# A change to a kernel

A Trainium2 kernel in raw Bass. Each change is traced through the code before it is run; then its result is given, and at the end why.

## The inputs

From the reference program:

~~~python
D_MODEL = 1024
BATCH = 1
SEQ = 512
DEPTH = 1
GLA_HEADS = 4
GLA_DK = 128
GLA_DV = 256
GLA_GATE_RANK = 16
GLA_TAU = 16.0
GLA_CHUNK = 64
NSA_HEADS = 8
NSA_GROUPS = 2
NSA_REP = NSA_HEADS // NSA_GROUPS
NSA_DH = 64
NSA_CMP_LEN = 32
NSA_CMP_STRIDE = 16
NSA_SLC_LEN = 64
NSA_N_SEL = 16
NSA_WINDOW = 512
NSA_Q_BLOCK = 128
D_FF = 2816
RMS_EPS = 1e-6
NEG = -1e30
GLA_QK_W = GLA_HEADS * GLA_DK
GLA_V_W = GLA_HEADS * GLA_DV
NSA_Q_W = NSA_HEADS * NSA_DH
NSA_KV_W = NSA_GROUPS * NSA_DH
NSA_GATE_W = NSA_HEADS * 3
IN_SPLITS = (GLA_QK_W, GLA_QK_W, GLA_V_W, GLA_V_W, GLA_GATE_RANK,
             NSA_Q_W, NSA_KV_W, NSA_KV_W, NSA_KV_W, NSA_KV_W, NSA_KV_W, NSA_KV_W,
             NSA_GATE_W, D_MODEL, D_MODEL)
IN_WIDTH = 4 * GLA_QK_W // 2 + 2 * GLA_V_W + GLA_GATE_RANK + NSA_Q_W + 6 * NSA_KV_W + NSA_GATE_W + 2 * D_MODEL
GRID_W = 64
D_MIX = D_MODEL
D_CONV = D_MIX // 2
D_ATTN = D_MIX - D_CONV
HEAD_DIM = 64
N_HEADS = D_ATTN // HEAD_DIM
CONV_WIDTH = 31
def setup_inputs(seed=0):
    out = dict(first_inputs(seed))
    for name, value in second_inputs(seed + 1).items():
        if name != "x":
            out[name + "_2"] = value
    return out
def setup_inputs(seed=0):
    import zlib
    import numpy as np
    out = dict(_drawn_inputs(seed))
    spreads = {}
    factors = {'nsa_cmp_pe_k': 8.0,
     'norm1_g_2': 8.0,
     'q_norm_g_2': 8.0,
     'k_norm_g_2': 8.0,
     'rpb_2': 8.0,
     'dw_bias_2': 20.001,
     'conv_ln_g_2': 29.197,
     'conv_ln_b_2': 31.276,
     'norm2_g_2': 5.865}
    for name, (base, spread) in spreads.items():
        noise = np.random.default_rng([zlib.crc32(name.encode()), seed]).standard_normal(out[name].shape)
        drawn = base * np.exp(spread * noise) if base else spread * noise
        out[name] = jnp.asarray(drawn.astype(out[name].dtype))
    for name, factor in factors.items():
        out[name] = (out[name] * factor).astype(out[name].dtype)
    return out
~~~

## The kernel

This version passes the check below. Parts that the changes do not touch are left out, as marked.

~~~python
import functools
from contextlib import ExitStack
import numpy as np
import concourse.bass as bass
from concourse import mybir
ALU = mybir.AluOpType
ACT = mybir.ActivationFunctionType
F32 = mybir.dt.float32
F32R = mybir.dt.float32r
I32 = mybir.dt.int32
AX = mybir.AxisListType
P = 128
S = 512
TT = S // P
D = 1024
KD = D // P
# ... lines 17 to 22 left out
NH, NG, DH = 8, 2, 64
NR = NH // NG
CL, CST = 32, 16
NCMP = (S - CL) // CST + 1
NCP = 32
GATE_ROW = 32
GW, GR, NAC = 64, 8, 16
NACH = 16
QC = 16
KC = 32
# ... lines 33 to 70 left out
PH, NCHUNK, NTILE, NBLOCK = plan()
# ... lines 72 to 75 left out
FIRST_SLOT = (8, 13, 18, 23)
STEP_AT = {FIRST_SLOT[s // TT] + s % TT: s for s in range(4 * TT)}
SUMS_AT, SPREAD_AT, VALUES_AT = {6: 0, 11: 1, 16: 2, 19: 3}, {7: 0, 12: 1, 17: 2}, {10: 0, 15: 1, 18: 2}
OUT_AT = {14: 0, 19: 1, 24: 2}
OUT2 = ([(t, k) for k in (4, 5, 0, 1, 2, 3, 6) for t in range(4)] + [(t, k) for t in (4, 5) for k in range(4)]
        + [(t, 7) for t in range(4)] + [(t, k) for t in (4, 5) for k in range(4, 8)]
# ... lines 82 to 87 stand in the diff
           ("g_norm1", KD), ("g_norm2", KD), ("b_alpha", GH), ("gla_g", DV // P),
           ("dw_bias", 4), ("ln_g", 4), ("ln_b", 4), ("dw", 4 * TAPS), ("qn_g", 1), ("kn_g", 1),
           ("pe_k", CL), ("pe_v", CL), ("eps", 1)]
# ... lines 91 to 95 left out
CT_COLS = [("ident", P), ("ones", P), ("sel", KD * NACH), ("reset", S), ("causal64", P), ("bias0", S), ("bias1", S),
# ... lines 97 to 136 left out
def two_blocks_kernel(nc, A):
    with ExitStack() as ctx:
# ... lines 139 to 141 left out
        def sem(name):
            if name not in sems:
                sems[name] = ctx.enter_context(nc.semaphore(name))
            return sems[name]
# ... lines 146 to 156 left out
        sq = sb("sq", [P, 2, S])
# ... lines 158 to 174 left out
        hid = sb("hid", [P, 2, NCMP], F32, sc1)
# ... lines 176 to 180 left out
        with ExitStack() as early:
            kin_ = sb("kin", [P, 2, CL, NCMP], F32, early)
            w1k = sb("w1k", [P, CL, DH], F32, early)
            w1v = sb("w1v", [P, CL, DH], F32, early)
        kin = [kin_[:, i] for i in range(2)]
        with ExitStack() as gla:
            bT = sb("bT", [P, GH, S], F32, gla)
# ... lines 188 to 238 left out
        def columns_first(a):
            return a.rearrange("p (c r) -> p r c", r=GR)
        def by_column(a):
            return a.rearrange("p (r c) -> p c r", r=GR)
        def rows_first(a):
            return a.rearrange("p (r c) -> p r c", r=GR)
        B = [ctx.enter_context(nc.psum_tensor(f"bank{i}", [P, S], F32)) for i in range(8)]
# ... lines 246 to 254 left out
        ident, ones = cst("ident"), cst("ones")
        biasg = [cst("bias0"), cst("bias1")]
# ... lines 257 to 263 stand in the diff
        HEADS_OF_R = NG * sum(len(w) for w in WINDOWS)
# ... lines 265 to 291 left out
        M_DONE = (1, 2, 4, 5)
# ... lines 293 to 421 left out
        def _(act):
# ... lines 423 to 429 left out
            def ahead(p, j, it=0, last=False):
                if last and p.c0 + p.nc4 * (p.nt // 4 - 1) + j + 2 >= NCHUNK:
                    act.wait_ge(sem("chunk_done"), it * p.nc4 + (p.c0 + j + 1))
                    return
                s = (p.c0 + j) % 2
                n = (p.c0 + j) // 2 + 2
                act.wait_ge(sem(f"w_landed{s}"), it * (p.nc4 * 8) + 16 * n)
                act.wait_ge(sem("chunk_done"), it * p.nc4 + (p.c0 + j + 1))
                act.activation(wH[:, s, :], raw[:, s, :], ACT.Copy).then_inc(sem("w_hi"), 1)
            def ahead_beside(p, j, it, per):
                s = (p.c0 + j) % 2
                act.wait_ge(sem(f"w_landed{s}"), it * (per * 8) + 16 * ((p.c0 + j) // 2 + 2))
                act.wait_ge(sem("chunk_done"), it * per + (p.c0 + j + 1))
                act.activation(wH[:, s, :], raw[:, s, :], ACT.Copy).then_inc(sem("w_hi"), 1)
# ... lines 444 to 471 left out
            def square(n, src, it=0, wait=None):
# ... lines 473 to 476 left out
                act.activation(sq[:, n % 2, :], src(), ACT.Square).then_inc(sem("sq_ready"), 1)
# ... lines 478 to 521 left out
            def group(p, base, tiles=4):
                for q in range(tiles * p.nc4 // 4):
                    ahead(p, base * p.nc4 // 4 + q)
# ... lines 525 to 530 left out
            ahead(p, 1)
            rsqrt(1, B[4][:], D, (sem("sum_ready"), 1))
            ahead(p, 2)
            load_constants(0)
            ahead(p, 3)
            load_constants(1)
            for j in range(4):
                ahead(p, 4 + j)
                if j == 1:
                    load_constants(2)
                if j == 2:
                    act.dma_start(w1k[:], A["w1k"].rearrange("p (l o) -> p l o", o=DH)).then_inc(sem("small_landed"), 16)
                if j == 3:
                    act.dma_start(w1v[:], A["w1v"].rearrange("p (l o) -> p l o", o=DH)).then_inc(sem("small_landed"), 16)
                    load_compression()
            with act.Fori(2, 3) as it:
                for j in range(4):
                    ahead(p, j, it)
            act.wait_ge(sem("gate_T"), 1)
# ... lines 550 to 555 stand in the diff
            act.preload_act_table_set("natural_log_exp_and_others")
            def high_of_keys(br):
                for g, rows in enumerate(group_rows):
                    for half in (rows, group_rows[1 - g]):
                        act.activation(KX[br, g, 0][half], KSRC[br][rows], ACT.Copy).then_inc(sem("keys_hi"), 1)
            def log_gate(h):
# ... lines 562 to 565 left out
                act.activation(lnb, B[ALPHA_BANK[h]][:], ACT.Abs, bias=vec("b_alpha", h)).then_inc(sem("la_act"), 1)
                act.wait_ge(sem("la_act"), 3 * h + 1)
# ... lines 568 to 582 stand in the diff
            act.wait_ge(sem("bank_free"), NBANK + p.t0 + 24)
            act.wait_ge(sem("b_ready"), GH)
# ... lines 585 to 594 left out
            def head_of_gla(h):
# ... lines 596 to 598 left out
                ahead_beside(PH["r"], 0, h, 2)
                for e in range(2):
                    act.wait_ge(sem("gla_o"), h * 2 + (e + 1))
                    act.activation(sq[:, e, :], B[e][:], ACT.Square).then_inc(sem("gla_sq"), 1)
            def queries(r):
                for g, rows in enumerate(group_rows):
# ... lines 605 to 607 left out
            group(p, 26, 1)
            with act.Fori(0, GH - 1) as h:
                head_of_gla(h)
                ahead_beside(PH["r"], 1, h, 2)
# ... lines 612 to 617 stand in the diff
                for h in range(GH):
# ... lines 619 to 622 left out
                act.preload_act_table_set("exp_and_others")
            def tanh_of_r(n):
                act.wait_ge(sem("bank_free"), NBANK + PH["mgn"].t0)
# ... lines 626 to 628 left out
            def probabilities(r, j):
                k = r * (PER_R - 1) + j - 1
                done = maxima_before(r, j)
                for g in range(NG):
                    for u, (_, _, cols) in enumerate(windows(j)):
# ... lines 634 to 638 left out
            def over_sums(r, j):
                k = r * (PER_R - 1) + j - 1
                act.wait_ge(sem("nsa_gsc"), k + 1)
                for g in range(NG):
                    for u, (_, _, cols) in enumerate(windows(j)):
# ... lines 644 to 648 left out
            for s, (r, j) in enumerate(NSTEPS):
                if j == 0:
# ... lines 651 to 659 stand in the diff
                    over_sums(r, j)
                if (r, j) == (0, 0):
                    root_of_heads()
                for n in TANH_AT.get(s, ()):
# ... lines 664 to 670 left out
            for kt in range(KD):
                if kt == OG_ROOM:
                    act.wait_ge(sem("chunk_done"), PH["mgn"].c0 + 2 * KD)
                act.activation(aH[:, kt, :], pj[:, GRR + kt, :], ACT.Copy).then_inc(sem("og_hi"), 1)
            ahead_beside(PH["mgn"], 3, NR - 1, 4)
            heads_out(NR - 1)
            def gate(dst, tiles):
                act.wait_ge(sem("bank_free"), NBANK + PH["mgn"].t0 + tiles)
# ... lines 679 to 690 left out
            act.preload_act_table_set("natural_log_exp_and_others")
# ... lines 692 to 694 left out
            ahead(PH["gu1"], 0)
            high_of_x("h2", "g_ffn_pre", "res1", None, kts=range(4, 6))
            ahead(PH["gu1"], 1)
            high_of_x("h2", "g_ffn_pre", "res1", None, kts=range(6, KD))
            for kt in range(KD):
                square(2 * KD + kt, lambda: xT[:, kt, :])
                if kt == 1:
                    ahead(PH["gu1"], 2)
            def swiglu(p, before, norm, by_k=False):
                def silu(it, j):
                    act.wait_ge(sem("ff_gate"), it * 2 + (before + j + 1))
                    act.activation(sq[:, j, :], sq[:, j, :], ACT.Silu).then_inc(sem("ff_silu"), 1)
                def high_f(it, j):
                    act.wait_ge(sem("ff_f"), it * 2 + (before + j + 1))
                    act.activation(fH[:, bass.ds(it * 2 + j, 1), :], tmp[:, j, :].unsqueeze(1), ACT.Copy)\
                        .then_inc(sem("ff_fH"), 1)
                if by_k:
                    ahead(p, 3)
                    rsqrt(*norm)
                    act.preload_act_table_set("silu_and_others")
                    ahead(p, 0, 1)
                    silu(0, 0)
                    high_f(0, 0)
                    silu(0, 1)
                    ahead(p, 1, 1)
                    high_f(0, 1)
                    ahead(p, 2, 1)
                    silu(1, 0)
                    high_f(1, 0)
                    silu(1, 1)
                    ahead(p, 3, 1)
                    high_f(1, 1)
                else:
                    ahead(p, 0)
                    ahead(p, 1)
                    rsqrt(*norm)
                    ahead(p, 2)
# ... lines 732 to 734 left out
                    ahead(p, 3)
                    high_f(0, 1)
                with act.Fori(2 if by_k else 1, p.nt // 4) as it:
                    for j in range(2):
                        ahead(p, 2 * j, it)
                        silu(it, j)
                        ahead(p, 2 * j + 1, it)
                        high_f(it, j)
            swiglu(PH["gu1"], 0, (3, B[5][:], D, (sem("sum_ready"), 3), nr[:], B[4][:]), True)
# ... lines 744 to 755 left out
            def square_of_head(kind, pp):
# ... lines 757 to 760 left out
                act.activation(sq[:, "qk".index(kind), :], pk[:, slot_of(kind, pp), :], ACT.Square).then_inc(sem("qk_sq"), 1)
# ... lines 762 to 775 left out
            def probabilities(s):
                for hf in range(2):
                    act.wait_ge(sem("na_max"), 2 * s + hf + 1)
                    act.activation(p2[:, s % 3, hf, :], p2[:, s % 3, hf, :], ACT.Exp, scale=-1.0, bias=nm2[:, s, hf:hf + 1],
                                   accum_out=rs2[:, s, hf:hf + 1]).then_inc(sem("na_exp"), 1)
# ... lines 781 to 785 left out
            def values(pp, half):
                act.wait_ge(sem("na_VT"), 2 * pp + half + 1)
                if pp >= 2:
                    act.wait_ge(sem("na_pv"), TT * (pp - 1))
                act.activation(VS[:, pp % 2, 2 * half:2 * half + 2],
                               B[6 if pp < 3 else 4][:].rearrange("p (i v d) -> p i v d", i=2, v=2), ACT.Copy).then_inc(sem("na_VS"), 1)
# ... lines 792 to 851 left out
            def tanh_of_conv(j):
                act.wait_ge(sem("conv_x"), j + 1)
                act.activation(sq[:, j % 2, :], yT[:, j, :], ACT.Tanh, scale=0.5).then_inc(sem("conv_tanh"), 1)
# ... lines 855 to 905 left out
        def _(pe):
# ... lines 907 to 960 left out
            def total_with_last(used, bank):
# ... lines 962 to 964 left out
                token_sums(bank, sq[:, (used - 1) % 2, :], False, True).then_inc(sem("sum_ready"), 1)
# ... lines 966 to 973 left out
            def total(used, bank):
                pe.wait_ge(sem("sq_used"), used)
                pe.matmul(bank[:], ones, ssum[:], start=True, stop=True).then_inc(sem("sum_ready"), 1)
# ... lines 977 to 981 left out
            def group(g, tiles=4, **kw):
                tile_products(p, 0, 4 * g, tiles, aH, aL, **kw)
            pe.wait_ge(sem("bank_free"), NBANK)
            for k in range(KD):
# ... lines 986 to 1005 left out
                if k == 5:
                    pe.wait_ge(sem("ones_landed"), 16)
                    total(KD, B[4])
# ... lines 1009 to 1012 left out
            group(2)
# ... lines 1014 to 1018 left out
                mm.then_inc(sem(name), 1)
# ... lines 1020 to 1027 stand in the diff
                        pe.wait_ge(sem("w_lo"), q + 1)
                    for t in range(TT):
                        if k == 0:
                            pe.wait_ge(sem("bank_free"), p.t0 + 4 * g + t + 1)
                        bank, tokens = B[(p.t0 + 4 * g + t) % NBANK], slice(t * P, (t + 1) * P)
                        pe.matmul(bank[:], aH[:, k, tokens], wH[:, s, cols], start=(k == 0), stop=False)
                        pe.matmul(bank[:], aL[:, k, tokens], wH[:, s, cols], start=False, stop=False)
                        mm = pe.matmul(bank[:], aH[:, k, tokens], wL[:, s, cols], start=False, stop=(k == KD - 1))
                    if k % 2:
                        mm.then_inc(sem("chunk_done"), 1)
            values_by_token(3)
# ... lines 1039 to 1058 stand in the diff
            for g in range(NG):
                r = slice(g * DH, (g + 1) * DH)
                pe.matmul(B[6][r, 0:NCMP], w2k[r, :], hid[r, 0, :], start=True, stop=True)
                mm = pe.matmul(B[(7, 5)[g]][0:NCMP, 0:DH], hid[r, 1, :], w2v[r, :], start=True, stop=True)
            mm.then_inc(sem("cmp_kv"), 1)
            group(5)
# ... lines 1065 to 1067 left out
            group(6, 3)
            def head_of_gla(h, ago):
# ... lines 1070 to 1097 left out
                for e in range(2):
                    ec = slice(e * P, (e + 1) * P)
                    for t in range(TT):
                        pe.matmul(B[e][:, t * P:(t + 1) * P], vS[:, t, ec], attnT[:, t, :], start=True, stop=(t == 0),
                                  skip_group_check=True)
                        for c in (2 * t, 2 * t + 1):
                            if c:
                                cc = slice(c * CH, (c + 1) * CH)
                                mm = pe.matmul(B[e][:, cc], st[:, c - 1, ec], qe[:, cc], start=False, stop=True,
# ... lines 1107 to 1115 stand in the diff
            vv = (vsS, vwS)
            rows = [slice(g * DH, (g + 1) * DH) for g in range(NG)]
            done = [0]
            def gate_products(n):
                for u in range(done[0], done[0] + n):
                    mm = beside(PH["mgn"], u // (4 * KD), 4, MBANK, (u % (4 * KD),), 1)
# ... lines 1122 to 1124 left out
            def scores(s, r, j):
                if j == 0:
                    pe.wait_ge(sem("nsa_qlo"), (r + 1) * NG)
                if s == 0:
                    pe.wait_ge(sem("keys_c"), 8)
                    pe.wait_ge(sem("keys_lo"), 8)
                if r + j:
                    pe.wait_ge(sem("nsa_max"), maxima_before(r, j))
                if j == 0:
                    for g in range(NG):
                        for i in range(TT):
                            mm = pe.matmul(B[SBANK[g]][:, i * 2 * NCP:(i + 1) * 2 * NCP], qst[:, r % 2, g, i * P:(i + 1) * P],
                                           kcx[:, g, :], start=True, stop=True)
                        mm.then_inc(sem("nsa_s"), 1)
                    return
                for g in range(NG):
                    for br, i, cols in windows(j):
                        for part in range(2):
                            mm = pe.matmul(B[SBANK[g]][:, cols], qst[:, r % 2, g, i * P:(i + 1) * P],
                                           KX[br, g, part][:, 0:(i + 1) * P], start=(part == 0), stop=(part == 1))
                    mm.then_inc(sem("nsa_s"), 1)
# ... lines 1146 to 1162 left out
            def values(r, j):
                out = B[OBANK[r % 2]]
                pe.wait_ge(sem("nsa_pTS"), r * T_OF_R + 1 + j * NG)
                if j == 0:
                    if r >= 2:
                        pe.wait_ge(sem("nsa_out"), r - 1)
                    pe.matmul(out[:], vcS[:], pT[0:NG * NCP, 0, :], start=True, stop=False,
                              skip_group_check=True).then_inc(sem("nsa_pv"), 1)
                    return
                for n, (br, i, kt) in enumerate(key_blocks(j)):
                    for g in range(NG):
                        mm = pe.matmul(out[rows[g], i * P:(i + 1) * P], vv[br][:, kt, rows[g]], pT[:, g, n * P:(n + 1) * P],
                                       start=False, stop=(br == 1 and kt == i), skip_group_check=True)
                mm.then_inc(sem("nsa_pv"), 1)
            pe.wait_ge(sem("bank_free"), NBANK + PH["mgn"].t0)
# ... lines 1178 to 1204 left out
            p = PH["gu1"]
# ... lines 1206 to 1221 left out
            for t in range(4, 8):
                if t == 6:
                    pe.wait_ge(sem("bank_free"), NBANK + p.t0 + 1)
                tile_products(p, 0, t, 1, aH, aL, alone=B[gu1_bank(t)], idle=True,
                              after=(lambda k: total(3 * KD, B[5]) if k == 6 else None) if t == 4 else None)
            with pe.Fori(2, p.nt // 4) as it:
                tile_products(p, it, 0, 4, aH, aL)
            gemm(PH["dn1"], fH, fL, first=("ff_fL", 2))
            total_with_last(4 * KD, B[4])
# ... lines 1231 to 1234 left out
            def add_up(k):
                pe.wait_ge(sem("sq_ready"), 4 * KD + k + 1)
                pe.matmul(B[6][:], ones, sq[:, k % 2, :], start=(k == 0), stop=(k == KD - 1),
# ... lines 1238 to 1265 left out
            def value_turns(pp, half):
# ... lines 1267 to 1274 left out
                for i in (2 * half, 2 * half + 1):
                    for v in range(2):
                        k0 = KEY_BASE[i] * GR + v * P
                        mm = pe.transpose(bank[:, (i % 2 * 2 + v) * P:(i % 2 * 2 + v + 1) * P],
# ... lines 1279 to 1291 stand in the diff
                    if between and hf == 0:
                        between()
                        pe.wait_ge(sem("na_s"), 2 * s + 1)
            def turned(s):
# ... lines 1296 to 1301 left out
                for hf in range(2):
                    for v in range(2):
                        n = 2 * hf + v
                        mm = pe.transpose(B[4][:, n * P:(n + 1) * P], p2[:, s % 3, hf, v * P:(v + 1) * P], ident)
                mm.then_inc(sem("na_pT"), 1)
            def values(s):
                pp, i = s // TT, s % TT
                pe.wait_ge(sem("na_pTS"), s + 1)
                pe.wait_ge(sem("na_VS"), 2 * pp + 1 + i // 2)
                if i == 0:
                    pe.wait_ge(sem("na_lo"), pp)
                for v in range(2):
                    for hf in range(2):
                        n = 2 * hf + v
                        mm = pe.matmul(B[5][heads[hf], i * P:(i + 1) * P], VS[:, pp % 2, i, v, heads[hf]],
                                       pT2[:, s % 3, n * P:(n + 1) * P], start=(v == 0), stop=(v == 1), skip_group_check=True)
                mm.then_inc(sem("na_pv"), 1)
# ... lines 1319 to 1348 left out
            for t in range(2, NT2):
# ... lines 1350 to 1352 left out
                for k in range(KD):
                    if k == 1:
                        if t in STEP_AT:
                            scores(STEP_AT[t])
                        if t - 3 in STEP_AT:
                            values(STEP_AT[t - 3])
# ... lines 1359 to 1362 left out
                    if k == 4 and t == NT2 - 1:
                        pe.wait_ge(sem("ln_add"), 3)
                        pe.wait_ge(sem("conv_out"), 3)
                        pe.matmul(B[7][:], ones, ssum[:], start=True, stop=True).then_inc(sem("sum_ready"), 1)
                    if k == 2 and t in SPREAD_AT:
                        head_spread(SPREAD_AT[t], 0)
                    if k == 3 and t - 1 in STEP_AT:
                        turned(STEP_AT[t - 1])
                    if k == (4 if SUMS_AT.get(t) else 6) and t in SUMS_AT:
                        head_sums(SUMS_AT[t])
                    if k == 5 and t in SPREAD_AT:
                        head_spread(SPREAD_AT[t], 1)
                    mm = block_product(B[(p.t0 + t) % NBANK if t < 4 else t % 2], (p.c0 + t) % 2, k, aH[:, k, :], aL[:, k, :], k == 0, k == KD - 1)
                mm.then_inc(sem("chunk_done"), 1)
            p = PH["out2"]
# ... lines 1378 to 1387 stand in the diff
                    head_spread(3, slot - 20)
                if slot == 20 and b == 2:
                    pe.wait_ge(sem("sq_used"), 5 * KD + 4)
                    token_sums(B[7], ssum, True, True).then_inc(sem("sum_ready"), 1)
                if slot == 20 and b == 3:
                    spread_root(3, B[7])
                if slot == 22 and b == 3:
                    value_turns(3, 0)
                if slot == 23 and b == 2:
# ... lines 1397 to 1399 left out
                if t not in seen:
# ... lines 1401 to 1411 left out
                    if t == 5:
                        pe.wait_ge(sem("conv_val"), 4)
# ... lines 1414 to 1421 left out
                H, L = (aH[:, k, :], aL[:, k, :]) if k < 4 else (mH[:, k - 4, :], mL[:, k - 4, :])
# ... lines 1423 to 1429 stand in the diff
                else:
                    mm = product()
                seen.add(t)
                if n % CB == CB - 1:
                    mm.then_inc(sem("chunk_done"), 1)
                elif n in OUT2_ALONE:
                    mm.then_inc(sem("out2_tile"), 1)
                elif (t, k) == (7, 3):
                    mm.then_inc(sem("out2_conv"), 1)
            gemm(PH["gu2"], first="h4_lo", mid=lambda: total(5 * KD + 4 + KD, B[4]), turn=4)
            gemm(PH["dn2"], fH, fL, first=("ff_fL", KF + 2))
        @block.vector
        def _(dve):
# ... lines 1443 to 1445 left out
                ins.then_inc(sem("dve_link"), 1)
                dve.wait_ge(sem("dve_link"), chain[0])
# ... lines 1448 to 1461 left out
            def add_square(n, it=0):
                dve.wait_ge(sem("sq_ready"), it * 4 + (n + 1))
                dve.wait_ge(sem("sq_used"), it * 4 + n)
                dve.tensor_tensor(ssum[:], ssum[:], sq[:, n % 2, :], ALU.add).then_inc(sem("sq_used"), 1)
# ... lines 1466 to 1469 left out
            def token_root(n, bank, width, guess=root):
# ... lines 1471 to 1475 left out
                dve.scalar_tensor_tensor(root, root_t, 1.5, guess, ALU.add, ALU.mult).then_inc(sem("root_ready"), 1)
# ... lines 1477 to 1512 left out
            def add_first_squares(a, b):
                for n in range(a, b):
                    dve.wait_ge(sem("sq_ready"), n + 1)
                    dve.wait_ge(sem("sq_used"), n)
                    if n:
                        dve.tensor_tensor(ssum[:], ssum[:], B[6 + n % 2][:], ALU.add).then_inc(sem("sq_used"), 1)
# ... lines 1519 to 1531 left out
            def group(g, tiles=4, first=0):
                for t in range(4 * g + first, 4 * g + first + tiles):
                    dve.wait_ge(sem("chunk_done"), p.c0 + t + 1)
                    slot = t + IN1_FIRST if t < IN1_EARLY else t - IN1_EARLY
                    dve.tensor_tensor(pj[:, slot, :], B[(p.t0 + t) % NBANK][:], nr[:], ALU.mult)\
                        .then_inc(sem("bank_free"), 1)
# ... lines 1538 to 1541 left out
            for i, (tile, pe_name) in enumerate(((KCT, "pe_k"), (VCT, "pe_v"))):
                for a in range(CL // CST):
                    src = pj[:, tile, a * CST:a * CST + NCMP * CST].rearrange("p (n b) -> p b n", b=CST)
                    pos = pv[:, PV_AT[pe_name] + a * CST:PV_AT[pe_name] + (a + 1) * CST].unsqueeze(2)\
                        .to_broadcast([P, CST, NCMP])
                    dve.tensor_tensor(kin[i][:, a * CST:(a + 1) * CST, :], src, pos, ALU.add).then_inc(sem("kin_ready"), 1)
# ... lines 1548 to 1554 left out
            def values_by_token(g):
                dve.wait_ge(sem("chunk_done"), p.c0 + 4 * g + 4)
                for t in range(TT):
                    dve.tensor_scalar(v_by_token[:, t, (g - 3) * S:(g - 2) * S], B[(p.t0 + 4 * g + t) % NBANK][:], root[:, t:t + 1],
                                      None, ALU.mult).then_inc(sem("bank_free"), 1)
# ... lines 1560 to 1562 left out
                dve.wait_ge(sem("la_act"), 3 * h + 3)
# ... lines 1564 to 1586 left out
            dve.tensor_copy(kcT[:, 0:NCMP], B[6][:, 0:NCMP]).then_inc(sem("cmp_out"), 1)
# ... lines 1588 to 1624 left out
            group(6, 1, 2)
            dve.wait_ge(sem("bank_free"), NBANK + PH["r"].t0)
            dve.wait_ge(sem("attn_zero"), 1)
            def head_of_gla(h):
# ... lines 1629 to 1633 left out
                for c in range(NCH - 1):
# ... lines 1635 to 1638 left out
                    else:
                        dve.wait_ge(sem("gla_st"), h * (NCH - 1) + c)
# ... lines 1641 to 1646 stand in the diff
                gate_tile(h, 1)
                dve.wait_ge(sem("gla_ms"), h + 1)
                dve.tensor_scalar(bT[:, bass.ds(h, 1), :], B[4][:], 1.0 / DV, EPS, ALU.mult, ALU.add)\
# ... lines 1650 to 1655 left out
            def low_of_queries(r):
                for g, rows in enumerate(group_rows):
                    dve.wait_ge(sem("nsa_qhi"), r * NG + g + 1)
                    dve.scalar_tensor_tensor(qst[group_rows[1 - g], r % 2, g, :], pj[rows, NQ + r, :], DH ** -0.5 * 2.0 ** r,
                                             qst[rows, r % 2, g, :].bitcast(F32), ALU.mult, ALU.subtract).then_inc(sem("nsa_qlo"), 1)
# ... lines 1661 to 1665 left out
            def compressed(r):
                for g in range(NG):
# ... lines 1668 to 1671 left out
                    dve.tensor_tensor(scS[:, :, g, :], parts[:, 0], biasc[:, :, g, :], ALU.add).then_inc(sem("cmp_half"), 1)
                    dve.wait_ge(sem("cmp_half"), r * NG + g + 1)
                    dve.tensor_tensor(scS[:, :, g, :], parts[:, 1], scS[:, :, g, :], ALU.add).then_inc(sem("nsa_max"), 1)
# ... lines 1675 to 1679 left out
            def compressed_over_sums(r):
                dve.wait_ge(sem("cmp_exp"), r + 1)
                dve.tensor_reduce(csum[:], scS[:], AX.X, ALU.add).then_inc(sem("cmp_dve"), 1)
# ... lines 1683 to 1759 left out
            def add_gated(t):
# ... lines 1761 to 1764 left out
                dve.tensor_tensor(mix_bank(t), mix_bank(t), sg[:, t, :], ALU.add).then_inc(sem("pn_mix"), 1)
# ... lines 1766 to 1775 left out
            def residual_and_low(src, gain, name, use, next_gain, spread, lows_last=False):
                dve.wait_ge(sem("root_spread"), spread)
                for kt in range(KD):
# ... lines 1779 to 1781 left out
                    dve.tensor_tensor(xT[:, kt, :], xT[:, kt, :], tmp[:, kt % 2, :], ALU.add).then_inc(sem(name), 1)
# ... lines 1783 to 1792 left out
            def swiglu_pair(p, before, it, j, gate_bank, up_bank, gate_done, up_done):
                dve.wait_ge(sem("chunk_done"), it * 4 + (p.c0 + gate_done))
                dve.wait_ge(sem("ff_fL"), it * 2 + (before + j + 1))
                dve.tensor_tensor(sq[:, j, :], gate_bank[:], nr[:], ALU.mult).then_inc(sem("bank_free"), 1)
# ... lines 1797 to 1802 left out
                dve.tensor_tensor(tmp[:, j, :], tmp[:, j, :], sq[:, j, :], ALU.mult).then_inc(sem("ff_f"), 1)
# ... lines 1804 to 1827 left out
            def out_of_psum(t):
# ... lines 1829 to 1840 left out
                dve.tensor_tensor(dst.rearrange("p (c r) -> p c r", r=GR), by_column(bank),
                                  nrc[:].rearrange("p (c r) -> p c r", r=GR), ALU.mult).then_inc(sem("bank_free"), 1)
# ... lines 1843 to 1847 left out
            def taps(n):
                for _ in range(n):
# ... lines 1850 to 1852 left out
                    if u == 0:
# ... lines 1854 to 1856 left out
                        dve.tensor_scalar(B[7][:], up[:, c, 0:S], pv[:, w:w + 1], vec("dw_bias", c), ALU.mult, ALU.add)\
                            .then_inc(sem("conv_step"), 1)
                    else:
                        dve.wait_ge(sem("conv_step"), steps[0])
                        dve.scalar_tensor_tensor(B[7][:], up[:, c, u:u + S], pv[:, w + u:w + u + 1], B[7][:],
                                                 ALU.mult, ALU.add).then_inc(sem("conv_step"), 1)
                    steps[0] += 1
            def masked_max(s):
                pp, i = s // TT, s % TT
                if s == 0:
                    dve.wait_ge(sem("bias_landed"), 16 * 6)
# ... lines 1868 to 1876 stand in the diff
            def over_sums(s):
# ... lines 1878 to 1884 left out
            def head_roots(pp):
                r, x, t = hroot, hroot_x, hroot_t
                dve.wait_ge(sem("qk_ln"), pp + 1)
                link(dve.tensor_scalar(x, B[6][:, 0:4 * TT], 1.0 / DH, EPS, ALU.mult, ALU.add))
# ... lines 1889 to 1891 left out
                dve.scalar_tensor_tensor(r, t, 1.5, r, ALU.add, ALU.mult).then_inc(sem("qk_root"), 1)
            def normed(pp, of):
                dve.wait_ge(sem("qk_spread"), 2 * pp + of + 1)
                a = pk[:, slot_of("qk"[of], pp), :]
                dve.scalar_tensor_tensor(a, a, vec(("qn_g", "kn_g")[of]), B[6 if pp < 3 else 4][:], ALU.mult, ALU.mult)\
                    .then_inc(sem("qk_normed"), 1)
# ... lines 1898 to 1901 left out
            for t in range(1, NT2):
                out_of_psum(t - 1)
                if t == 3:
                    link(dve.tensor_copy(nrc[:].rearrange("p (c r) -> p c r", r=GR), by_column(nr[:])))
                if t in OUT_AT and t < NT2 - 1:
                    low_out(OUT_AT[t])
                left = TAPS_AT.get(t, 0)
# ... lines 1909 to 1914 left out
                if t in STEP_AT:
                    masked_max(STEP_AT[t])
                if t in SPREAD_AT:
                    normed(SPREAD_AT[t], 0)
                taps(left // 2)
                left -= left // 2
                if t - 1 in STEP_AT:
                    copied(STEP_AT[t - 1])
                if t in STEP_AT:
                    over_sums(STEP_AT[t])
                if t == 15:
                    dve.wait_ge(sem("conv_out"), 2)
                    dve.wait_ge(sem("sum_ready"), 4)
                    dve.tensor_tensor(ssum[:], yT[:, 0, :], yT[:, 1, :], ALU.add).then_inc(sem("ln_add"), 1)
                taps(left)
                if t in SPREAD_AT:
                    normed(SPREAD_AT[t], 1)
                if t == NT2 - 2:
                    dve.wait_ge(sem("conv_step"), 3 * TAPS)
                    dve.wait_ge(sem("ln_add"), 1)
                    dve.tensor_tensor(ssum[:], B[7][:], ssum[:], ALU.add).then_inc(sem("ln_add"), 1)
                    dve.wait_ge(sem("ln_add"), 2)
                    dve.wait_ge(sem("conv_add"), TAPS + 1)
                    dve.tensor_tensor(ssum[:], ssum[:], yT[:, 3, :], ALU.add).then_inc(sem("ln_add"), 1)
# ... lines 1939 to 1943 left out
            for j in range(4):
                dve.scalar_tensor_tensor(yT[:, j, :], B[7][:], -1.0 / S, yT[:, j, :], ALU.mult, ALU.add)\
# ... lines 1946 to 1948 left out
            dve.tensor_tensor(ssum[:], sq[:, 0, :], sq[:, 1, :], ALU.add).then_inc(sem("sq_used"), 2)
# ... lines 1950 to 1959 left out
            def scaled(j):
                dve.scalar_tensor_tensor(yT[:, j, :], yT[:, j, :], vec("ln_g", j), B[7][:], ALU.mult, ALU.mult)\
                    .then_inc(sem("conv_val"), 1)
                dve.wait_ge(sem("conv_val"), j + 1)
                dve.tensor_scalar(yT[:, j, :], yT[:, j, :], vec("ln_b", j), None, ALU.add).then_inc(sem("conv_x"), 1)
# ... lines 1965 to 1968 left out
            def low_of_conv(j):
                dve.wait_ge(sem("conv_hi"), j + 1)
                dve.scalar_tensor_tensor(aL[:, j, :], yT[:, j, :], 0.5, aH[:, j, :].bitcast(F32), ALU.mult, ALU.subtract)\
                    .then_inc(sem("conv_lo"), 1)
# ... lines 1973 to 1978 left out
            low_of_conv(0)
            normed(3, 1)
            silu_of_conv(1)
            copied(11)
            low_of_conv(1)
# ... lines 1984 to 1986 left out
            over_sums(12)
            scaled(3)
            low_of_conv(2)
            silu_of_conv(3)
            masked_max(13)
            low_of_conv(3)
            clear_sum(7)
            copied(12)
            low_out(2)
            over_sums(13)
# ... lines 1997 to 2005 left out
            alone = list(OUT2_ALONE.values())
            def add_attended(t):
# ... lines 2008 to 2011 left out
                dve.tensor_tensor(xT[:, t, :], B[OUT2_BANK[t]][:], xT[:, t, :], ALU.add).then_inc(sem("bank_free"), 1)
# ... lines 2013 to 2033 left out
            for t in range(KD):
                dve.wait_ge(sem("chunk_done"), p.c0 + (t // 4) * p.nc4 + p.last_chunk(t % 4))
                dve.tensor_tensor(xT[:, t, :], B[(p.t0 + t) % NBANK][:], xT[:, t, :], ALU.add).then_inc(sem("bank_free"), 1)
def lay_out(inputs):
# ... lines 2038 to 2058 left out
    gu1 = blocks(pairs(f["w_ffn_gate"], f["w_ffn_up"]))
# ... lines 2060 to 2085 left out
           "w1k": both_groups(f["nsa_cmp_w1_k"]), "w1v": both_groups(f["nsa_cmp_w1_v"]),
# ... lines 2087 to 2101 left out
~~~

## The check

Each version is built for the chip and then run in the instruction-level simulator with its race detector on. The run must end, and the outputs must be finite and agree with the reference within bounds. A version can fail by a data race, a semaphore race, a deadlock, NaN or inf, wrong values, a read of memory that it has not written, or a refusal by the build. The simulator fills memory that was never written with NaN and refuses most reads of bytes that still belong to an earlier tile.

## Change 1, to the kernel above

~~~diff
--- before.py
+++ after.py
@@ -82,6 +82,7 @@
         + [(t, k) for t in (6, 7) for k in range(8)])
 OUT2_BANK = (0, 6, 3, 1, 2, 7, 4, 5)
 OUT2_ALONE = {36: 0, 37: 1, 38: 2, 43: 4}
+ONE_BANK = range(10, 13)
 TAP_CHANNELS = (0, 1, 2)
 TAPS_AT = {2: 2, 3: 6, 4: 6, 5: 6, 6: 6, 7: 5, 8: 3, 9: 6, 10: 6, 11: 6, 12: 5, 13: 6, 14: 6, 15: 6, 16: 6, 17: 6, 18: 6}
 PV_COLS = [("g_mix_pre", KD), ("g_mix_post", KD), ("g_ffn_pre", KD), ("g_ffn_post", KD),
@@ -257,7 +258,7 @@
         biasc = cst("biasc").rearrange("p (i g n) -> p i g n", g=NG, n=NCP)
         maskc = cst("maskc").rearrange("p (i g n) -> p i g n", g=NG, n=NCP)
         TANH_AT = {1: (0, 1), 3: (2, 3), 5: (4, 5), 7: (6, 7)}
-        SILU_AT = {n + 1: tiles for n, tiles in TANH_AT.items()}
+        SILU_AT = {2: (0, 1), 4: (2, 3), 7: (4, 5), 8: (6, 7)}
         WINDOWS = ((), ((0, 0), (0, 2)), ((0, 1), (1, 1)), ((0, 3),), ((1, 0), (1, 2)), ((1, 3),))
         PER_R = len(WINDOWS)
         NSTEPS = [(r, j) for r in range(NR) for j in range(PER_R)]
@@ -550,6 +551,7 @@
             act.activation(gates[:], B[6][:].rearrange("p (t c) -> p t c", t=TT)[:, :, GATE_ROW:GATE_ROW + 3 * NH],
                            ACT.Sigmoid).then_inc(sem("gates_ready"), 1)
             group(p, 12)
+            group(p, 16, 3)
             act.wait_ge(sem("cmp_hid"), 1)
             for i in range(2):
                 act.activation(hid[:, i, :], B[7][:, i * 64:i * 64 + NCMP], ACT.Silu).then_inc(sem("hid_ready"), 1)
@@ -568,15 +570,15 @@
                 act.activation(lnb, lnb, ACT.Exp, scale=-1.0).then_inc(sem("la_act"), 1)
                 act.wait_ge(sem("la_act"), 3 * h + 2)
                 act.activation(lnb, lnb, ACT.Ln, bias=1.0).then_inc(sem("la_act"), 1)
+            group(p, 19, 1)
             log_gate(0)
             log_gate(1)
-            group(p, 16, 2)
             act.wait_ge(sem("kin_ready"), 4)
             act.wait_ge(sem("v_S"), 2)
             high_of_keys(0)
+            group(p, 20, 1)
             high_of_keys(1)
-            group(p, 18, 2)
-            group(p, 20)
+            group(p, 21, 3)
             log_gate(2)
             log_gate(3)
             group(p, 24, 2)
@@ -612,6 +614,7 @@
                 factors_of_gla(h + 1)
             head_of_gla(GH - 1)
             queries(0)
+            act.wait_ge(sem("nsa_qlo"), 1)
             ahead_beside(PH["r"], 1, GH - 1, 2)
             def root_of_heads():
                 act.wait_ge(sem("gla_head"), GH + 1)
@@ -651,9 +654,11 @@
                     act.wait_ge(sem("cmp_sub"), r + 1)
                     act.activation(scS[:], scS[:], ACT.Exp, scale=2.0 ** -r).then_inc(sem("cmp_exp"), 1)
                 else:
-                    if j - 1 in M_DONE:
+                    if j - 1 in M_DONE and s != 2:
                         ahead_beside(PH["mgn"], M_DONE.index(j - 1), r, 4)
                     probabilities(r, j)
+                if s == 1:
+                    ahead_beside(PH["mgn"], 0, 0, 4)
                 if j == 0 and r:
                     ahead_beside(PH["mgn"], 3, r - 1, 4)
                 if j:
@@ -1020,8 +1025,8 @@
             for t in range(TT):
                 mm = pe.transpose(B[7][:, t * P:(t + 1) * P], nr[:, t * P:(t + 1) * P], ident)
             mm.then_inc(sem("nr_T"), 1)
-            def values_by_token(g):
-                for k in range(KD):
+            def values_by_token(g, ks=range(KD)):
+                for k in ks:
                     q = p.c0 + 4 * g + k // 2
                     s, cols = q % 2, slice(k % 2 * S, (k % 2 + 1) * S)
                     if k % 2 == 0:
@@ -1039,20 +1044,27 @@
             pe.wait_ge(sem("small_landed"), 16 * 5)
             pe.wait_ge(sem("kin_ready"), 4)
             pe.wait_ge(sem("v_root"), 1)
-            for i, w1 in enumerate((w1k, w1v)):
-                for l in range(CL):
+            def hidden_of_blocks(a, b):
+                for n in range(a, b):
+                    i, l = n // CL, n % CL
                     for g in range(NG):
                         r = slice(g * DH, (g + 1) * DH)
-                        mm = pe.matmul(B[7][r, i * 64:i * 64 + NCMP], w1[r, l, :], kin[i][r, l, :],
+                        mm = pe.matmul(B[7][r, i * 64:i * 64 + NCMP], (w1k, w1v)[i][r, l, :], kin[i][r, l, :],
                                        start=(l == 0), stop=(l == CL - 1))
-            mm.then_inc(sem("cmp_hid"), 1)
+                return mm
+            hidden_of_blocks(0, 22)
+            values_by_token(4, range(0, 2))
+            hidden_of_blocks(22, 43)
+            values_by_token(4, range(2, 4))
+            hidden_of_blocks(43, 2 * CL).then_inc(sem("cmp_hid"), 1)
+            values_by_token(4, range(4, 6))
             def log_gate(h):
                 pe.matmul(B[ALPHA_BANK[h]][:], wa2[:, h * DK:(h + 1) * DK], pj[0:RANK, MISC, :], start=True, stop=True)\
                     .then_inc(sem("alpha_z"), 1)
             pe.wait_ge(sem("v_S"), 2)
             log_gate(0)
             log_gate(1)
-            values_by_token(4)
+            values_by_token(4, range(6, KD))
             pe.wait_ge(sem("hid_ready"), 2)
             pe.wait_ge(sem("gates_ready"), 1)
             pe.wait_ge(sem("b_ready"), 2)
@@ -1107,9 +1119,8 @@
                                                skip_group_check=True)
                     mm.then_inc(sem("gla_o"), 1)
                 gate_products()
-                pe.wait_ge(sem("gla_sq"), h * 2 + 2)
-                pe.matmul(B[4][:], ones, sq[:, 0, :], start=True, stop=False)
-                pe.matmul(B[4][:], ones, sq[:, 1, :], start=False, stop=True).then_inc(sem("gla_ms"), 1)
+                pe.wait_ge(sem("gla_sqs"), h + 1)
+                pe.matmul(B[4][:], ones, sq[:, 0, :], start=True, stop=True).then_inc(sem("gla_ms"), 1)
             head_of_gla(0, 3)
             with pe.Fori(1, GH) as h:
                 head_of_gla(h, 0)
@@ -1279,13 +1290,13 @@
                                           pk[:, slot_of("v", pp), k0:k0 + P], ident)
                 mm.then_inc(sem("na_VT"), 1)
             heads = [slice(hf * DH, (hf + 1) * DH) for hf in range(2)]
-            def scores(s, between=None):
+            def scores(s, between=None, second=3):
                 pp, i = s // TT, s % TT
                 if i == 0:
                     pe.wait_ge(sem("qk_normed"), 2 * (pp + 1))
                 pe.wait_ge(sem("na_max"), 2 * s)
                 for hf in range(2):
-                    out = B[2][:, hf * GR * KC:(hf + 1) * GR * KC] if between else B[2 + hf][:, 0:GR * KC]
+                    out = B[2][:, hf * GR * KC:(hf + 1) * GR * KC] if between else B[(2, second)[hf]][:, 0:GR * KC]
                     pe.matmul(out, pk[heads[hf], slot_of("q", pp), i * P:(i + 1) * P],
                               pk[heads[hf], slot_of("k", pp), KEY_BASE[i] * GR:(KEY_BASE[i] + KC) * GR],
                               start=True, stop=True, skip_group_check=True).then_inc(sem("na_s"), 1)
@@ -1378,10 +1389,10 @@
             seen = set()
             for n, (t, k) in enumerate(OUT2):
                 slot, b = NT2 + n // 4, n % 4
+                if b == 2 and slot - 2 in STEP_AT and slot < 28:
+                    values(STEP_AT[slot - 2])
                 if b == 2 and slot - 1 in STEP_AT:
                     turned(STEP_AT[slot - 1])
-                if b == 3 and slot - 2 in STEP_AT and slot < 28:
-                    values(STEP_AT[slot - 2])
                 if slot == 28 and b == 0:
                     values(15)
                 if slot in (20, 21) and b == 3:
@@ -1423,7 +1434,11 @@
                 def product():
                     return block_product(B[OUT2_BANK[t]], (p.c0 + n // CB) % 2, n % CB, H, L, t not in seen, OUT2[n + 1:].count((t, k)) == 0 and
                                          all(o[0] != t for o in OUT2[n + 1:]))
-                if b == 0 and slot in STEP_AT:
+                if b == 0 and STEP_AT.get(slot, 0) >= ONE_BANK.stop:
+                    pe.wait_ge(sem("conv_val"), 4)
+                    scores(STEP_AT[slot], second=7)
+                    mm = product()
+                elif b == 0 and slot in STEP_AT:
                     last = []
                     scores(STEP_AT[slot], lambda: last.append(product()))
                     mm = last[0]
@@ -1641,6 +1656,7 @@
                         dve.scalar_tensor_tensor(st[:, c, :], st[:, c - 1, :], dec[:, c:c + 1], u, ALU.mult, ALU.add)\
                             .then_inc(sem("gla_st"), 1)
                 dve.wait_ge(sem("gla_sq"), h * 2 + 2)
+                dve.tensor_tensor(sq[:, 0, :], sq[:, 0, :], sq[:, 1, :], ALU.add).then_inc(sem("gla_sqs"), 1)
                 dve.wait_ge(sem("gla_qk"), h * 3 + 3)
                 dve.tensor_scalar(pj[:, bass.ds(h + GQ, 1), :], B[0][:].unsqueeze(1), vec("gla_g", 0), None, ALU.mult)
                 dve.tensor_scalar(pj[:, bass.ds(h + GK, 1), :], B[1][:].unsqueeze(1), vec("gla_g", 1), None, ALU.mult).then_inc(sem("gla_raw"), 1)
@@ -1868,9 +1884,10 @@
                 if s >= 3:
                     dve.wait_ge(sem("na_pT"), s - 2)
                 for hf in range(2):
-                    one = s >= 10
+                    one = s in ONE_BANK
                     dve.wait_ge(sem("na_s"), 2 * s + 2 if one else 2 * s + hf + 1)
-                    src = B[2][:, hf * GR * KC:(hf + 1) * GR * KC] if one else B[2 + hf][:, 0:GR * KC]
+                    second = 7 if s >= ONE_BANK.stop else 3
+                    src = B[2][:, hf * GR * KC:(hf + 1) * GR * KC] if one else B[(2, second)[hf]][:, 0:GR * KC]
                     dve.tensor_tensor_reduce(out=p2[:, s % 3, hf, :], in0=src, in1=bmk[:, (0, 1, 1, 2)[i], 2 * pp + hf, :],
                                              scale=-1.0, scalar=3e38, op0=ALU.add, op1=ALU.min, accum_out=nm2[:, s, hf:hf + 1])\
                         .then_inc(sem("na_max"), 1)
~~~

### Trace

Step 1. The hunks in order.
- `ONE_BANK = range(10, 13)` is new.
- `SILU_AT` becomes {2, 4, 7, 8}.
- ACT gains `group(p, 16, 3)` before the `cmp_hid` wait. Later groups become 19, 20 and 21..23, around `log_gate` and `high_of_keys`.
- ACT gains a wait `nsa_qlo` >= 1.
- `ahead_beside(PH["mgn"], 0, 0, 4)` moves from s=2 to s=1.
- PE: `values_by_token(4)` is cut into pairs of k and laced with `hidden_of_blocks`, which writes B[7].
- PE/DVE in GLA: DVE sums the two squares into `sq[:, 0, :]` with new semaphore `gla_sqs`. PE does one matmul into B[4].
- PE: `scores` gets `second`. Steps 13..15 use B[2] and B[7], and `values` moves ahead of `turned`.
- DVE: `masked_max` follows the same bank choice.

Step 2. SILU_AT. Tiles (4,5) get tanh at step 5 and silu at 7; (6,7) get tanh at 7 and silu at 8. Every tanh still precedes its silu, and all eight tiles remain present. The destinations of `tanh_of_r` are left out, so reuse between tiles 4,5 and 6,7 cannot be read here.

Step 3. ACT aheads in the first phase. `values_by_token` gives q = p.c0 + 4*4 + k//2, so k=0,1 is chunk 16, k=2,3 is 17, k=4,5 is 18 and k=6,7 is 19. `ahead(p, j)` waits for `chunk_done` >= c0+j+1. Aheads 16, 17 and 18 therefore need k pairs 0-1, 2-3 and 4-5. All three are on PE before `log_gate(0)`, and none needs ACT's hid Silu. Can ACT block PE? PE's k=4,5 needs chunk 18, copied by ahead(16), which needs only chunk 16 done. This chain moves forward. Ahead(19) needs k=6,7, which follow PE's `v_S` wait and two alpha matmuls. The chunk-19 high copy is ahead(17), already done. PE's `hid_ready` wait comes after k=7. No cycle among the printed ACT and PE lines.

Step 4. Who makes `w_lo`? The printed DVE `group` has only `chunk_done` waits and evacuations; the producer is left out. If it stood behind `la_act` or `keys_hi` a cycle could form, since ahead(18) now precedes `log_gate(0)` and ahead(20) precedes `high_of_keys(1)`. Nothing printed shows such an order, so this stays open as a risk. Coverage of ACT aheads is 12..15, 16..18, 19, 20, 21..23, then 24: each once, ascending.

Step 5. Banks of the laced hunk. `values_by_token` writes B[(p.t0+4g+t) % NBANK], the hidden products write B[7]. Is B[7] in that rotation? `bank_free` >= p.t0+4g+t+1 is paired with `NBANK + p.t0` waits. If NBANK were 8, two successive groups would cover B[7], yet the passing kernel ran `values_by_token(3)` straight after `nr_T` transposes into B[7], and `values_by_token(4)` without a `hid_ready` wait while ACT reads B[7]. The rotation therefore appears to leave B[7] out (B[4] is also used for totals beside it), though the definition is left out. For tiles 16..19 the k=0 waits on `bank_free` protect the reused bank.

Step 6. Accumulation. n=0..21, 22..42 and 43..63 give i=0, l=0..31 and i=1, l=0..31 exactly once. `start=(l == 0)` stays first in each group. The PSUM page of the Trainium skill says a starting matmul clears bits over its own bank and quadrants; value products in another bank do not disturb B[7]. `cmp_hid` sits on n=63, and matmuls complete in program order. `kin` and `w1k` share scope bytes with later GLA buffers such as bT; ACT's `log_gate` still follows its `cmp_hid` wait, so that guard remains for bT.

Step 7. GLA squares. Head h: ACT Squares e=0 and e=1 bring `gla_sq` to 2h+2. DVE waits for it, writes `sq[:, 0, :]` and raises `gla_sqs` to h+1; PE waits h+1. For h=0 the values are 2, 1, 1; for h=2, 6, 3, 3; for h=3, 8, 4, 4. Can ACT overwrite too early? ACT's next square waits on `gla_o` >= 2(h+1)+1, raised by PE matmuls issued after the B[4] matmul of head h, which complete after it. The read of `sq[:, 1, :]` finished before `gla_sqs`, which PE has already waited for. Ordered. The value ones^T(sq0+sq1) equals the former two-matmul sum up to rounding. Operands are two SBUF fp32 tensors from partition 0, and the in-place output is elementwise: legal. PE's `gate_products()` still precedes the wait, and DVE needs nothing after it in order to add.

Step 8. `nsa_qlo` >= 1 on ACT. DVE raises it after `nsa_qhi` >= 1, which `queries(0)` issues just before. Could DVE wait for the delayed copy first? That copy feeds a chunk two ahead, and the r chunk products of head 3 use weights prepared earlier. DVE's exact place of `low_of_queries(0)` is left out; no printed DVE wait names `w_hi`.

Step 9. Moved mgn ahead. At s=1 it runs after `probabilities(0,1)` and before `over_sums(0,1)`; at s=2 it is skipped by `s != 2`. So j index 0 for r=0 runs once. M_DONE[0]=1 says the chunk closes in step 1. Whether PE closes it before turning step 1's probabilities is in left-out lines.

Step 10. Bank 7 steps. FIRST_SLOT gives s=10,11 at slots 20,21; s=12 at 23; 13,14,15 at 24,25,26. PE takes the B[7] branch for s >= 13, the shared B[2] branch for 10..12. DVE: `one` for 10..12, `second = 7` for >= 13. They agree. The previous reader of B[7] is `scaled(3)`, and PE waits `conv_val` >= 4. DVE runs `scaled(3)` before `masked_max(13)`, so there is no cycle. For s=14, `na_max` >= 28 says both halves of 13 were read.

Step 11. Who next writes B[7]? OUT2_BANK[5] = 7. Tile 5 first appears at n=32, slot 28, b=0. At that point `values(15)` has just waited for `na_pTS` >= 16, which follows `masked_max(15)`. Tile 5 therefore writes after the last read. Tile 4 in B[2] first comes at slot 27; its waits are left out, but B[2] was already used by step 15 before.

Step 12. `values` before `turned` at b=2. Slot 25: `values(12)` needs `na_pTS` 13 and `na_lo` 3. DVE gives `copied(12)` then `low_out(2)`, before `over_sums(13)`, so neither needs `turned(13)`. Slot 22: `values(10)` needs `copied(10)`, fed by `turned(10)` at slot 21. Slot 27: `values(14)` needs `turned(14)` at slot 26. In the one-tile phase the order is unchanged.

Step 13. Weighing. No fault follows from printed lines. The residual risk is a deadlock through the unseen `w_lo` producer or PE step order. The riskiest new access is the scores into B[7], closed by `pe.wait_ge(sem("conv_val"), 4)` before and by `values(15)` ahead of tile 5 after. The forecast is a pass.

Verdict before the run: it passes the check (chance of passing: 75 in 100).

### Result

The version passed the check.

## Why change 1 passed

A near version failed with a data race:

~~~text
RaceCondition: Single-core race (core 0)
WRITE(bT) without proper synchronization with prior op READ(kin) which is PE instruction #498, but this WRITE is only synchronized with PE instructions through #473.
Prior Instruction I-3349 :  PE Matmult out=[dt.float32@bank7_set:[[512, 64], [1, 31]]] in=[dt.float32@kin_set+682:[[1984, 64], [1, 31]], dt.float32@w1k_set+1408:[[2048, 64], [1, 64]]] start_tensor_calc=False stop_tensor_calc=False tile_size=(64, 64) tile_position=(0, 0) 
[cut]
~~~

From that version to this one (the hunks that bear on the fault; 13 others are left out):

~~~diff
--- before.py
+++ after.py
@@ -551,6 +552,9 @@
                            ACT.Sigmoid).then_inc(sem("gates_ready"), 1)
             group(p, 12)
+            group(p, 16, 3)
+            act.wait_ge(sem("cmp_hid"), 1)
+            for i in range(2):
+                act.activation(hid[:, i, :], B[7][:, i * 64:i * 64 + NCMP], ACT.Silu).then_inc(sem("hid_ready"), 1)
             act.preload_act_table_set("natural_log_exp_and_others")
-            group(p, 16, 1)
             def high_of_keys(br):
                 for g, rows in enumerate(group_rows):
@@ -567,17 +571,13 @@
                 act.wait_ge(sem("la_act"), 3 * h + 2)
                 act.activation(lnb, lnb, ACT.Ln, bias=1.0).then_inc(sem("la_act"), 1)
+            group(p, 19, 1)
             log_gate(0)
             log_gate(1)
-            group(p, 17, 2)
-            act.wait_ge(sem("cmp_hid"), 1)
-            for i in range(2):
-                act.activation(hid[:, i, :], B[7][:, i * 64:i * 64 + NCMP], ACT.Silu).then_inc(sem("hid_ready"), 1)
-            act.preload_act_table_set("natural_log_exp_and_others")
             act.wait_ge(sem("kin_ready"), 4)
             act.wait_ge(sem("v_S"), 2)
             high_of_keys(0)
-            group(p, 19, 1)
+            group(p, 20, 1)
             high_of_keys(1)
-            group(p, 20)
+            group(p, 21, 3)
             log_gate(2)
             log_gate(3)
@@ -1056,4 +1055,8 @@
             hidden_of_blocks(0, 22)
             values_by_token(4, range(0, 2))
+            hidden_of_blocks(22, 43)
+            values_by_token(4, range(2, 4))
+            hidden_of_blocks(43, 2 * CL).then_inc(sem("cmp_hid"), 1)
+            values_by_token(4, range(4, 6))
             def log_gate(h):
                 pe.matmul(B[ALPHA_BANK[h]][:], wa2[:, h * DK:(h + 1) * DK], pj[0:RANK, MISC, :], start=True, stop=True)\
@@ -1062,8 +1065,4 @@
             log_gate(0)
             log_gate(1)
-            values_by_token(4, range(2, 4))
-            hidden_of_blocks(22, 43)
-            values_by_token(4, range(4, 6))
-            hidden_of_blocks(43, 2 * CL).then_inc(sem("cmp_hid"), 1)
             values_by_token(4, range(6, KD))
             pe.wait_ge(sem("hid_ready"), 2)
~~~

The pass holds most narrowly at reused SBUF bytes. `kin`, `w1k` and `w1v` live in the `early` scope and `bT` in the following `gla` scope, so a `bT` write must follow the hidden products that read the bytes it overwrites. Here `hidden_of_blocks(43, 2 * CL).then_inc(sem("cmp_hid"), 1)` precedes PE's `log_gate(0)`. ACT also passes `act.wait_ge(sem("cmp_hid"), 1)` before its own `log_gate(0)`, whose `la_act` increments DVE waits for.

The near version issued blocks 22 to 63 after both alpha matmuls, and ACT waited for `cmp_hid` only after its two log gates. Its message names WRITE(bT) against READ(kin). The `kin` offset is 682 = 22 × 31 and the `w1k` offset 1408 = 22 × 64, so the read is block 22, the first of `hidden_of_blocks(22, 43)`. Between the second alpha matmul and that block stood `values_by_token(4, range(2, 4))`, 2 × 4 × 3 = 24 matmuls. This fits #473 (likely that alpha matmul) and #498 = 473 + 24 + 1. The writing instruction is cut from the message; it likely follows the alpha chain.

The rule comes from the message: a write needs synchronization with the prior read of the bytes. The Trainium skill adds that matmuls complete in program order, so one increment on block 63 covers all.

On a chip. No chip run of this version is shown, and a pass in the simulator leaves that open.

The trace in hindsight. Step 6 decided it: "ACT's `log_gate` still follows its `cmp_hid` wait, so that guard remains for bT". That is the order the near version lacked, though the step did not add that PE also puts all 64 blocks before its alpha matmuls, and step 13 ranked B[7] as the riskiest access instead.

Steps 2, 4, 8 and 9 rested on left-out lines: the `tanh_of_r` destination, the `w_lo` producer, the place of `low_of_queries(0)`, and PE's mgn order. Step 5 inferred the bank rotation, and steps 10 to 12 took NT2 as 20. The run settles, for the simulator, that none of these gives a deadlock, a race or values outside the bounds.

To carry over. When matmuls are moved past another product on PE, check that the semaphore chain guarding each write into reused SBUF bytes starts after the last matmul that reads those bytes, not only after the first pieces.
